# A change to a kernel

A Trainium2 kernel in raw Bass. Each change is traced through the code before it is run; then its result is given, and at the end why.

## The inputs

From the reference program:

~~~python
D_MODEL = 1024
BATCH = 1
SEQ = 256
DEPTH = 1
DEC_BATCH = 8
DEC_SEQ = 1
PAST_LEN = 2048
PAGE_SIZE = 128
A_HEADS = 8
HEAD_DIM = 64
A_WIDTH = A_HEADS * HEAD_DIM
PATTERNS = ((128, 1), (512, 4), (2048, 16))
MAX_WINDOW = 2048
BLOCK = 128
NUM_BUCKETS = 32
MAX_DISTANCE = 2048
SCALE = HEAD_DIM ** -0.5
NEG = -1e30
R_HEADS = 8
R_HEAD = 64
R_WIDTH = R_HEADS * R_HEAD
DECAY_LORA = 64
AAA_LORA = 64
GATE_LORA = 128
GN_EPS = 64e-5
N_RWKV_COLS = 3 * R_WIDTH + DECAY_LORA + AAA_LORA + GATE_LORA
N_IN_COLS = 3 * A_WIDTH + N_RWKV_COLS + 2 * D_MODEL
N_EXPERTS = 32
TOP_K = 4
D_EXPERT = D_MODEL
SWIGLU_LIMIT = 7.0
SWIGLU_ALPHA = 1.702
MOE_BLOCK = 128
RMS_EPS = 1e-6
kernel_name = 'dilated_rwkv7_moe_hybrid_step'
_drawn_inputs = setup_inputs
def setup_inputs(seed: int = 0) -> dict:
    key = jax.random.key(seed)
    ks = iter(jax.random.split(key, 40))
    nrm = lambda shape, scale: jax.random.normal(next(ks), shape, jnp.float32) * scale
    wbuf = min(MAX_WINDOW, PAST_LEN)
    L = DEPTH
    return {
        'x_prompt': nrm((BATCH, SEQ, D_MODEL), 1.0),
        'x_sample': nrm((DEC_BATCH, DEC_SEQ, D_MODEL), 1.0),
        'cache_k': nrm((L, DEC_BATCH, wbuf, A_HEADS, HEAD_DIM), 1.0),
        'cache_v': nrm((L, DEC_BATCH, wbuf, A_HEADS, HEAD_DIM), 1.0),
        'state_wkv': nrm((L, DEC_BATCH, R_HEADS, R_HEAD, R_HEAD), 0.3),
        'state_shift': nrm((L, DEC_BATCH, N_RWKV_COLS), 1.0),
        'rel_bias': nrm((NUM_BUCKETS, A_HEADS), 0.3),
        'ln1': 1.0 + nrm((L, D_MODEL), 0.01),
        'w_in': nrm((L, D_MODEL, N_IN_COLS), D_MODEL ** -0.5),
        'rwkv_mu': jax.random.uniform(next(ks), (L, N_RWKV_COLS), jnp.float32),
        'w0': jax.random.uniform(next(ks), (L, R_WIDTH), jnp.float32, -4.0, 1.0),
        'w_decay_up': nrm((L, DECAY_LORA, R_WIDTH), 0.5 * DECAY_LORA ** -0.5),
        'a0': nrm((L, R_WIDTH), 0.1),
        'w_a_up': nrm((L, AAA_LORA, R_WIDTH), AAA_LORA ** -0.5),
        'w_g_up': nrm((L, GATE_LORA, R_WIDTH), GATE_LORA ** -0.5),
        'k_k': 0.85 + nrm((L, R_WIDTH), 0.05),
        'k_a': 1.0 + nrm((L, R_WIDTH), 0.05),
        'r_k': nrm((L, R_HEADS, R_HEAD), 0.1),
        'gn_w': 1.0 + nrm((L, R_WIDTH), 0.01),
        'gn_b': nrm((L, R_WIDTH), 0.01),
        'w_branch_a': nrm((L, A_WIDTH, D_MODEL), A_WIDTH ** -0.5),
        'w_branch_b': nrm((L, R_WIDTH, D_MODEL), R_WIDTH ** -0.5),
        'w_out': nrm((L, D_MODEL, D_MODEL), D_MODEL ** -0.5),
        'ln2': 1.0 + nrm((L, D_MODEL), 0.01),
        'w_router': nrm((L, D_MODEL, N_EXPERTS), D_MODEL ** -0.5),
        'b_router': nrm((L, N_EXPERTS), 0.01),
        'w_gate_up': nrm((L, N_EXPERTS, D_MODEL, 2 * D_EXPERT), D_MODEL ** -0.5),
        'b_gate_up': nrm((L, N_EXPERTS, 2 * D_EXPERT), 0.01),
        'w_down': nrm((L, N_EXPERTS, D_EXPERT, D_MODEL), D_EXPERT ** -0.5),
        'b_down': nrm((L, N_EXPERTS, D_MODEL), 0.01),
        'ln_f': 1.0 + nrm((D_MODEL,), 0.01),
    }
def setup_inputs(seed=0):
    import zlib
    import numpy as np
    out = dict(_drawn_inputs(seed))
    spreads = {}
    factors = {'ln1': 2.77,
     'gn_w': 21.521,
     'gn_b': 36.812,
     'b_gate_up': 23.156,
     'b_down': 64.0,
     'ln_f': 166.049,
     'ln2': 4.089,
     'b_router': 4.273}
    for name, (base, spread) in spreads.items():
        noise = np.random.default_rng([zlib.crc32(name.encode()), seed]).standard_normal(out[name].shape)
        drawn = base * np.exp(spread * noise) if base else spread * noise
        out[name] = __import__('jax').numpy.asarray(drawn.astype(out[name].dtype))
    for name, factor in factors.items():
        out[name] = (out[name] * factor).astype(out[name].dtype)
    return out
~~~

## The kernel

This version passes the check below. Parts that the changes do not touch are left out, as marked.

~~~python
import concourse.bass as bass
from concourse import mybir
from contextlib import ExitStack
import numpy as np
F32 = mybir.dt.float32
I32 = mybir.dt.int32
ALU = mybir.AluOpType
ACT = mybir.ActivationFunctionType
AX = mybir.AxisListType
D = 1024
S = 256
NB = 8
T = S + NB
ROWS = [128, 128, NB]
NM = len(ROWS)
KD = D // 128
H = 8
# ... lines 18 to 24 left out
NE = 32
FE = 1024
SLOT = 64
OWN = NB
FREE = SLOT - OWN
PASSES = -(-S // FREE)
# ... lines 31 to 38 left out
P_LN1, P_MU, P_W0, P_A0, P_KK, P_KA, P_RK, P_GW, P_GB, P_N = 0, 8, 22, 26, 30, 34, 38, 42, 46, 50
CONSTS = (("ident", 128), ("ones", 128), ("slots", 128), ("idstack", 64), ("quad", 72), ("head_sum", 128), ("head_mean", 128),
          ("lo8", 128), ("up8", 128), ("up16", 128), ("up32", 128), ("strict", 128), ("incl", 128), ("neg_incl", 128), ("before", 128))
# ... lines 42 to 47 stand in the diff
    same = lambda n: p // n == c // n
    m = {
        "ident": p == c, "ones": p >= 0 * c, "head_sum": same(64), "head_mean": same(64) / 64.0,
        "lo8": same(8) & (c < p), "up8": same(8) & (p < c), "up16": same(16) & ~same(8) & (p < c),
        "up32": same(32) & ~same(16) & (p < c), "strict": same(32) & (p < c), "incl": same(32) & (p <= c),
        "neg_incl": -1.0 * (same(32) & (p <= c)), "before": p < c, "slots": 0 * p + np.where(c % SLOT < OWN, -0.5, c % SLOT - OWN + 1),
# ... lines 54 to 64 left out
    def count(d):
# ... lines 66 to 69 left out
    for dist, rows in ((dist_p, H), (dist_s, NB * H)):
# ... lines 71 to 76 left out
def psum_jobs():
    jobs = ["ln1T"] + [f"hT{m}{g}" for m in range(NM) for g in range(2)]
    pr = lambda first, last: [f"pr{n}" for n in range(first, last + 1)]
# ... lines 80 to 89 left out
    for k in ("A8", "Aub", "Auk", "A2", "A2T", "Brk", "X1T", "A4", "Brb", "X", "XT", "LX", "X2", "X2T", "LX2", "AV", "MT"):
        jobs += [f"{k}{par}" for par in range(2)]
        if k == "A2T":
            jobs += pr(41, 41)
    jobs += [f"HG{par}{m}" for par in range(2) for m in range(2)]
    jobs += [f"{k}{r}" for k in ("Y0", "Rp") for r in range(2)]
    jobs += STATE_JOBS
# ... lines 97 to 105 stand in the diff
MORDER = (2, 0, 1)
GROUPS = range(7)
GC = 6
def build(nc, A, O):
    jobs = psum_jobs()
# ... lines 111 to 118 stand in the diff
        def sem(name):
            return ctx.enter_context(nc.semaphore(name))
        RING = sb("ring", 24576)
        WORK = sb("work", 28600)
        PS = [ctx.enter_context(nc.psum_tensor(f"ps{b}", [128, 512], F32)) for b in range(8)]
        def view(base, off, *dims):
            n = int(np.prod(dims))
            v = base[:, off:off + n]
            if len(dims) > 1:
                names = "abcd"[:len(dims)]
                v = v.rearrange("p (" + " ".join(names) + ") -> p " + " ".join(names),
                                **{k: d for k, d in zip(names[1:], dims[1:])})
            return v
# ... lines 132 to 137 left out
        C = {n: view(WORK, at, w) for (n, w), at in zip(CONSTS, starts)}
# ... lines 139 to 188 left out
        mixT = view(WORK, 17576, KD, T)
# ... lines 190 to 220 left out
        natB = view(RING, 20480 + 3072, 2, 512)
        aA, aAT, aL1T, aL2T, aAuk, aBrk, aBrb, aA2, aA2T, aI, aIm = arr
        AV = aL1T
        HG = view(RING, 1024 * 10, 2, 2, 4, 128)
        TT = view(RING, 0, NCH, 4, 64)
        Zc = view(RING, 1024 * 4, NCH, 4, 64)
        stc = [view(RING, 1024 * 8 + 256 * i, 4, 64) for i in range(NCH)]
# ... lines 228 to 234 stand in the diff
        UNIT = [view(RING, 4096 * 5, 4096), view(RING, 4096 * 2, 4096), view(RING, 4096 * 3, 4096), view(WORK, KEPT, 4096),
                view(WORK, 13256, 4096), view(RING, 4096 * 4, 4096), view(WORK, 24504, 4096), view(RING, 0, 4096),
                view(RING, 4096, 4096), view(WORK, 4616, 4096)]
        acc = view(WORK, 4616, NM, D)
# ... lines 239 to 246 left out
        eps2, sq2, rs2, lss2, most, thr, marks = [kept(n) for n in (1, 3, 3, 1, 1, PASSES, PASSES)]
# ... lines 248 to 250 left out
        h2 = view(WORK, 10184, NM, D)
        h2T = view(WORK, 17576, KD, T)
        ln2b = view(WORK, 20448, D)
# ... lines 254 to 267 left out
        sqh = place(2, 2)
# ... lines 269 to 283 left out
        XG = place(2, 4, 2, SLOT)
        actT = place(4, 128)
        yS = place(512)
        selg = place(2, 128)
        lgT = sg[:, 0:264]
        place = places(12232, 13256)
        selgT_e = [place(256), selgT]
        selg_e = [selg, place(2, 128)]
# ... lines 292 to 295 left out
        full = [sem(f"bank{b}_full") for b in range(8)]
        evac = [sem(f"bank{b}_evacuated") for b in range(8)]
        SEM = {}
        def S_(name):
            if name not in SEM:
                SEM[name] = sem(name)
            return SEM[name]
        def take(eng, job):
            eng.wait_ge(full[bank[job]], turn[job])
        def after(eng, *names):
            for job in names:
                eng.wait_ge(evac[bank[job]], turn[job])
        def psum(job, *dims, parts=128):
            return view(PS[bank[job]], 0, *dims)[:parts]
        class Chain:
# ... lines 311 to 316 left out
            def free(self, ins, job):
                ins.then_inc(evac[bank[job]], 1)
                self.eng.wait_ge(evac[bank[job]], turn[job])
            def ready(self, ins, name, n=1):
                ins.then_inc(S_(name), 1)
                self.eng.wait_ge(S_(name), n)
# ... lines 323 to 328 left out
        def _(sp):
            def load(dst, src, name):
                sp.dma_start(dst, src).then_inc(S_(name), 16)
            def wait_pe(job):
                sp.wait_ge(full[bank[job]], turn[job])
# ... lines 334 to 339 left out
            def load_win(i, part=""):
                c0, n = {"": (0, 768), "a": (0, 384), "b": (384, 384), "but last": (0, 640)}[part]
                src = A["w_in"][0, :, GROUPS[i] * 768 + c0:GROUPS[i] * 768 + c0 + n].rearrange("(k p) n -> p k n", p=128)
# ... lines 343 to 361 left out
            def load_cached(dst, src, b, name):
                for t, n, first, step in cuts:
                    rows = src[0, b, first:first + step * (n - 1) + 1:step].rearrange("s h d -> s (h d)")
# ... lines 365 to 374 left out
            sp.wait_ge(S_("pool_early"), 1)
# ... lines 376 to 379 left out
            sp.wait_ge(S_("st_qn"), 16)
# ... lines 381 to 393 left out
            for m in range(2):
                sp.dma_start(O["pk"][0, 0, m * 128:(m + 1) * 128].rearrange("s h d -> s (h d)"), kn[:, m, :]).then_inc(S_("st_out"), 16)
            sp.dma_start(O["sk"][0, :, 0].rearrange("b h d -> b (h d)"), kn[:NB, 2, :]).then_inc(S_("st_out"), 16)
            for b in range(4, NB):
                sp.wait_ge(S_("s_red"), b - 3)
# ... lines 399 to 401 left out
            for m in range(2):
                sp.dma_start(O["pv"][0, 0, m * 128:(m + 1) * 128].rearrange("s h d -> s (h d)"), vn[:, m, :]).then_inc(S_("st_out"), 16)
            sp.dma_start(O["sv"][0, :, 0].rearrange("b h d -> b (h d)"), vn[:NB, 2, :]).then_inc(S_("st_out"), 16)
            wait_pe("pr17")
            load_win(4)
            for v in range(4):
                sp.wait_ge(S_("s_red"), v + 5)
# ... lines 409 to 420 left out
            load(last_win, A["w_in"][0, :, 41 * 128:42 * 128].rearrange("(k p) n -> p k n", p=128), "ld_win_1")
            wait_pe("s7")
            sp.wait_ge(S_("st_sv"), 16)
            for vh in range(2):
                for b in range(NB):
# ... lines 426 to 436 stand in the diff
                        if n == 3:
# ... lines 438 to 461 stand in the diff
                for g in range(2):
                    sp.wait_ge(S_("y"), 2 * m + g + 1)
                    sp.dma_start(O["yp"][0, m * 128:(m + 1) * 128, g * 512:(g + 1) * 512], acc[:, m, g * 512:(g + 1) * 512]).then_inc(S_("st_y"), 16)
            sp.wait_ge(S_("st_y"), 16 * 4)
        @block.scalar
        def _(act):
            A_ = Chain(act, "act_step")
            def evacuate(job, dst, src, func=ACT.Copy, **kw):
                take(act, job)
                A_.free(nc.scalar.activation(dst, src, func, **kw), job)
# ... lines 472 to 480 left out
            for m in range(NM):
# ... lines 482 to 484 left out
                for c in range(4):
                    ins = nc.scalar.activation(hT[:, 4 + c, m * 128:m * 128 + n], psum(job, 4, n)[:, c], ACT.Copy,
                                               scale=parT[:, P_LN1 + 4 + c:P_LN1 + 5 + c])
# ... lines 488 to 611 left out
            A_(nc.scalar.activation(lss[:1], eps[:1], ACT.Sqrt))
            evacuate("wkv", wkvn[:64], psum("wkv", 4, 128, parts=64))
            for c in range(4):
                after(act, f"mu{c}")
                A_.ready(nc.scalar.activation(e4w[:, c, :], YT[:, c, :], ACT.Square), "y_sq", c + 1)
            for c in range(4):
# ... lines 618 to 651 stand in the diff
                m = MORDER[i]
                n = ROWS[m]
                act.wait_ge(S_("sel_r"), i + 1)
                A_.ready(nc.scalar.activation(rexp[:n, m, :], lgt[:n, m, 0:NE], ACT.Exp, bias=ngm[:n, m:m + 1]), "r_exp", i + 1)
            route_exp(0)
            route_exp(1)
            evacuate("lo1", lgT[:, 128 + NB:256 + NB], psum("lo1", 128))
            act.wait_ge(S_("gate_s_full"), 1)
# ... lines 660 to 669 stand in the diff
                    A_(nc.scalar.activation(XG[:, h_, :, e_, 0:OWN], h2T[:, 4 * h_:4 * h_ + 4, S:T], ACT.Copy))
            gathered(0, 1, BX)
            act.wait_ge(S_("gateT_full"), 1)
            A_(nc.scalar.activation(selgT[0:NE], PS[BX][0:NE, 0:256], ACT.Copy))
            nc.scalar.activation(selgT[64:64 + NE], PS[BX][0:NE, 0:256], ACT.Copy).then_inc(S_("selgT_out"), 1)
            act.wait_ge(S_("npass"), 1)
            nc.scalar.activation(lss2[:1], lss2[:1], ACT.Copy).then_inc(S_("y_out"), 1)
            passes = act.value_load(npass[0:1, 0:1], min_val=1, max_val=PASSES)
            def sigmoid(it):
                act.wait_ge(S_("gt"), it + 1)
                nc.scalar.activation(sg, gt, ACT.Sigmoid, scale=ALPHA).then_inc(S_("sg"), 1)
            def act_transposed(it):
                act.wait_ge(S_("actT_full"), it + 1)
                nc.scalar.activation(actT, PS[BX][:, :].rearrange("p (c s) -> p c s", c=4), ACT.Copy).then_inc(S_("actT_out"), 1)
            def expert_rows(it, used):
                act.wait_ge(S_("samp_out"), it + 1)
                act.wait_ge(S_("unit_used"), used)
                nc.scalar.activation(yS, PS[BY][:, :], ACT.Copy).then_inc(S_("y_out"), 1)
            def table(func, count):
                nc.scalar.activation(lss2[:1], eps2[:1], func).then_inc(S_("table"), 1)
                act.wait_ge(S_("table"), count)
# ... lines 691 to 704 stand in the diff
                    table(ACT.Sqrt, pr * 2 + 2)
                    expert_rows(pr * 2 + 1, pr * 12 + 22)
            for m in range(2):
# ... lines 708 to 715 stand in the diff
                    A_.ready(nc.scalar.activation(rss, PS[BX][:, 0:1], ACT.Sqrt, bias=eps2, scale=1.0 / D), "samp_rms", 1)
            for g in (1, 0):
                act.wait_ge(S_("y_samp"), 2 - g)
                if g:
                    act.wait_ge(S_("samp_rs"), 1)
                    A_(nc.scalar.activation(accs[64:64 + NB], accs[64:64 + NB], ACT.Copy, scale=rss[64:64 + NB]))
# ... lines 722 to 724 left out
        def _(pool):
            G_ = Chain(pool, "pool_step")
            pool.wait_ge(full[bank["hT21"]], turn["hT21"])
# ... lines 728 to 734 left out
            for a in range(8):
                pool.dma_start(B3[a * 16:a * 16 + 16, :, 128:384],
                               bass.AP(bvec_d.tensor, 127 + a * (NREL - 16), [[NREL - 1, 16], [BROWS * NREL, H], [1, 256]])).then_inc(S_("bias_rows"), 16)
# ... lines 738 to 750 left out
            pool.wait_ge(full[bank["s7"]], turn["s7"])
# ... lines 752 to 781 left out
            def load(dst, src, name):
                pool.dma_start(dst, src).then_inc(S_(name), 16)
# ... lines 784 to 792 left out
            pool.wait_ge(S_("mix"), KD)
# ... lines 794 to 801 left out
            pool.wait_ge(full[bank["ht21"]], turn["ht21"])
# ... lines 803 to 806 left out
            rows = [slice(g * 64, g * 64 + NB) for g in range(2)]
# ... lines 808 to 812 left out
        def _(dve):
# ... lines 814 to 848 left out
            def reduce_b(b):
                dve.wait_ge(S_("pool_prod"), b + 1)
                src = Kb[b % 4].rearrange("p t (h d) -> p t h d", h=H)
# ... lines 852 to 914 left out
            src, dst = scanX, scanY
            for i, reach in enumerate((1, 2, 4, 8, 16)):
                ins = tt(dst[:, :, CH:2 * CH], src[:, :, CH:2 * CH], src[:, :, CH - reach:2 * CH - reach], ALU.add)
                V.ready(ins, "scan_done", 1) if i == 4 else V(ins)
                src, dst = dst, src
# ... lines 920 to 969 left out
            rows = lambda t, pr: t[:, pr].rearrange("p m h t -> p (m h) t")
# ... lines 971 to 1075 left out
            def residual(m, halves=(0, 1)):
                n = ROWS[m]
                a = lambda g: acc[:n, m, g * 512:(g + 1) * 512]
                x = lambda g: h2[:n, m, g * 512:(g + 1) * 512]
                if m == 2:
                    take(dve, "wo2")
                    for j in range(4):
                        ins = tt(a(j % 2), PS[bank["wo2"]][32 * j:32 * j + n, :], x(j % 2) if j < 2 else a(j % 2), ALU.add)
                        V.free(ins, "wo2") if j == 3 else V(ins)
                else:
                    for g in halves:
                        take(dve, f"wo{m}{g}")
                        V.free(tt(a(g), psum(f"wo{m}{g}", 512, parts=n), x(g), ALU.add), f"wo{m}{g}")
            def norm2(i):
                m = MORDER[i]
# ... lines 1091 to 1100 stand in the diff
            def route(i):
                m = MORDER[i]
                n = ROWS[m]
                take(dve, f"ro{m}")
                V.free(tt(lgt[:n, m, 0:NE], psum(f"ro{m}", NE, parts=n), brow_r[:n], ALU.add), f"ro{m}")
                V(v.max(max8[:n, m, :], lgt[:n, m, :]))
                V(v.match_replace(rep[:n, m, :], max8[:n, m, :], lgt[:n, m, :], NEG))
# ... lines 1108 to 1122 stand in the diff
                n = ROWS[m]
                dve.wait_ge(S_("r_exp"), i + 1)
                V(tt(gate[:n, m, :], rexp[:n, m, :], selr[:n, m, :], ALU.mult))
# ... lines 1126 to 1133 stand in the diff
            V.free(v.tensor_copy(h2T[:, 4:KD, 128:256], psum("ht11", 4, 128)), "ht11")
            gates(0)
            route(2)
            dve.wait_ge(S_("gate_s_full"), 1)
            dve.wait_ge(S_("gate_s_out"), 2)
            for q in (0, 64):
                V(v.tensor_copy(gsamp[q:q + NB, 0:NE], PS[BX][q:q + NB, 64:64 + NE]))
            take(dve, "rk")
            for m in range(2):
                V(v.scalar_tensor_tensor(posx[:, m, 0:NE], psum("rk", 3, NE)[:, m, :], 1.0, selr[:, m, :], ALU.add, ALU.mult))
            V.ready(tt(sel, bc(C["slots"].rearrange("p (e s) -> p e s", e=2), 1, 2), bc(posx[:, :, 0:2], 3, SLOT), ALU.is_equal), "sel", 1)
            V.free(v.tensor_reduce(most, psum("rk", 3, NE)[:, 2, :], AX.X, ALU.max), "rk")
# ... lines 1146 to 1157 left out
            def activate(it, used):
                dve.wait_ge(S_("unit_used"), used)
                v.tensor_scalar(gt, PS[BG][:, :], LIMIT, None, ALU.min).then_inc(S_("gt"), 1)
                v.tensor_scalar(up, PS[BU][:, :], LIMIT, -LIMIT, ALU.min, ALU.max).then_inc(S_("up"), 1)
                dve.wait_ge(S_("gt"), it + 1)
                dve.wait_ge(S_("up"), it + 1)
                v.scalar_tensor_tensor(up, up, 1.0, gt, ALU.add, ALU.mult).then_inc(S_("upgt"), 1)
# ... lines 1165 to 1170 left out
            def sample_rows(it):
                dve.wait_ge(S_("y_out"), it + 2)
                dve.wait_ge(S_("samp_out"), it + 1)
                v.scalar_tensor_tensor(accs, yS, gsamp[:, bass.ds(it, 1)], accs, ALU.mult, ALU.add).then_inc(S_("samp_out"), 1)
            with dve.Fori(0, passes) as p:
                with dve.Fori(0, NE // 2) as pair:
# ... lines 1177 to 1183 stand in the diff
                    pick_bias(1, ex0 + 1)
                    for e_ in range(2):
                        for m in range(2):
                            v.tensor_scalar(selg_e[e_][:, m, :], C["slots"], posx[:, m, bass.ds(it0 + e_, 1)],
                                            gate[:, m, bass.ds(ex0 + e_, 1)], ALU.is_equal, ALU.mult).then_inc(S_("selg"), 1)
                    activate(it0, pr * 12 + 14)
                    pick_bias(0, ex0 + 2)
                    it1 = dve.snap(it0 + 1)
                    activate(it1, pr * 12 + 18)
                    sample_rows(it0)
                    sample_rows(it1)
            last = dve.snap(passes * NE)
            dve.wait_ge(S_("samp_out"), last + 1)
# ... lines 1197 to 1204 stand in the diff
                 .then_inc(S_("y"), 1)
            dve.wait_ge(S_("ld_lnf"), 16)
            sum_squares(0)
            dve.wait_ge(S_("rms3"), 1)
            V(v.reciprocal(rs2[:, 0:1], rs2[:, 0:1]))
# ... lines 1210 to 1219 left out
        def _(pe):
            mm = nc.tensor.matmul
            def give(job):
                if turn[job] > 1:
                    pe.wait_ge(evac[bank[job]], turn[job] - 1)
            def done(ins, job):
                ins.then_inc(full[bank[job]], 1)
            def transposes(job, pieces, width, parts=128):
                give(job)
                for n, src in enumerate(pieces):
                    rows = src.shape[0]
                    last = nc.tensor.transpose(PS[bank[job]][:parts, n * width:n * width + rows], src, C["ident"][:rows, :rows])
# ... lines 1232 to 1367 left out
            pe.wait_ge(S_("rk"), 1)
# ... lines 1369 to 1378 left out
            half = lambda r: slice(r * 64, r * 64 + 64)
# ... lines 1380 to 1504 left out
            def late_piece(d, first):
                def between(h):
                    if h % 2 and h // 2 + first < 4:
                        branch("ma", d, wa, oaT, [h // 2 + first])
# ... lines 1509 to 1530 left out
            pe.sem_inc(S_("unit_used"), 2)
# ... lines 1532 to 1538 left out
            for c in range(4):
                pe.wait_ge(S_("obT"), c + 1)
                if c == 2:
                    after(pe, "ma7")
                    pe.sem_inc(S_("unit_used"), 1)
                if c == 3:
                    pe.sem_inc(S_("unit_used"), 2)
                for d in range(KD):
                    if c == 0:
                        give(f"mb{d}")
# ... lines 1549 to 1572 stand in the diff
                    rows = slice(32 * (k % 4), 32 * (k % 4) + NE)
                    last = mm(PS[bank[job]][rows, at:at + n], wr[:, k, :], h2T[:, k, token:token + n], start=k < 4, stop=k >= 4)
                return last
            def gate_scores(m, at):
                n = ROWS[m]
                give(f"ro{m}")
                done(mm(psum(f"ro{m}", NE, parts=n), lgT[:, at:at + n], C["quad"][:, 32:32 + NE], start=True, stop=True), f"ro{m}")
            def bank_free(b):
                pe.wait_ge(evac[b], max(turn[j] for j in jobs if bank[j] == b))
            def open_sum(m, g):
                bank_free(BA[m][g])
                return mm(PS[BA[m][g]][:, :], C["ident"], acc[:, m, g * 512:(g + 1) * 512], start=True, stop=False)
# ... lines 1585 to 1616 stand in the diff
            logits("lo1", 0, 128, 128, range(0, 4))
            open_sum(0, 1)
            after(pe, "ht11")
            done(logits("lo1", 0, 128, 128, range(4, KD)), "lo1")
            give("rk")
            rk = psum("rk", 3, NE)
# ... lines 1623 to 1629 left out
            bank_free(BX)
            nc.tensor.transpose(PS[BX][0:NE, 0:NB], gate[:NB, 2, :], C["ident"][:NB, :NB])
            for g in range(2):
                last = mm(PS[BX][g * 64:g * 64 + 64, 64:64 + NE], C["idstack"][0:NB, 0:64], gate[:NB, 2, :], start=True, stop=True)
            last.then_inc(S_("gate_s_full"), 1)
            pe.wait_ge(S_("samp_x"), 2)
            open_sum(1, 1).then_inc(S_("unit_used"), 1)
# ... lines 1637 to 1644 stand in the diff
                last.then_inc(S_("xg_full"), 1)
            def bias(count, pick, ebias):
                pe.wait_ge(S_("pick"), count)
                for i, g in ((0, 0), (1, 1), (0, 1), (1, 0)):
                    q = slice((2 * i + g) * NE, (2 * i + g + 1) * NE)
                    mm(PS[(BG, BU)[i]][g * 64:g * 64 + 64, :], pick[q, :], ebias[q, :], start=True, stop=False)
# ... lines 1651 to 1665 left out
            pe.wait_ge(S_("xgT_out"), 1)
            pe.wait_ge(S_("gate"), 3)
            for m in range(2):
                last = nc.tensor.transpose(PS[BX][0:NE, m * 128:(m + 1) * 128], gate[:, m, :], C["ident"])
            last.then_inc(S_("gateT_full"), 1)
            pe.sem_inc(S_("actT_out"), 1)
            def combine(selgT_ready, y_ready, selgT):
                pe.wait_ge(S_("selgT_out"), selgT_ready)
                pe.wait_ge(S_("y_out"), y_ready)
                for m in range(2):
# ... lines 1676 to 1698 stand in the diff
                            last = mm(PS[bnk][g * 64:g * 64 + 64, :], lhs,
# ... lines 1700 to 1705 stand in the diff
                    last = nc.tensor.transpose(PS[BX][:, c * 128:(c + 1) * 128], up[:, c:512:4], C["ident"])
                last.then_inc(S_("actT_full"), 1)
            def down(i, e_, landed, ks=range(KD)):
# ... lines 1709 to 1715 stand in the diff
                        last = mm(PS[BY][g * 64:g * 64 + 64, :], lhs, UNIT[n % HOMES][:, w0:w0 + 512], start=k == 0, stop=k == KD - 1)
                    if k % 4 == 3:
                        last.then_inc(S_("unit_used"), 1)
# ... lines 1719 to 1728 stand in the diff
                gate_up(i, 1, pr, landed)
                pe.wait_ge(S_("selgT_out"), pr + 2)
                down(i, 0, landed, range(0, 4))
# ... lines 1732 to 1744 stand in the diff
            pe.wait_ge(S_("selgT_out"), pe.snap(passes * (NE // 2)) + 1)
            pe.wait_ge(S_("y_out"), end + 1)
            for m in range(2):
                for g in range(2):
                    q = slice(g * 64, g * 64 + 64)
                    mm(PS[BA[m][g]][:, :], selgT[q, m * 128:(m + 1) * 128], yS[q, :], start=False, stop=True)\
# ... lines 1751 to 1761 left out
def kernel(**inputs):
# ... lines 1763 to 1767 left out
    A = {n[3:]: nc.dram_tensor(n, a.shape, mybir.dt.from_np(a.dtype), kind="ExternalInput").ap() for n, a in arrays.items()}
# ... lines 1769 to 1772 left out
~~~

## The check

Each version is built for the chip and then run in the instruction-level simulator with its race detector on. The run must end, and the outputs must be finite and agree with the reference within bounds. A version can fail by a data race, a semaphore race, a deadlock, NaN or inf, wrong values, a read of memory that it has not written, or a refusal by the build. The simulator fills memory that was never written with NaN and refuses most reads of bytes that still belong to an earlier tile.

## Change 1, to the kernel above

~~~diff
--- before.py
+++ after.py
@@ -42,6 +42,7 @@
 KEPT = 520
 EARLY = 1672
 HOMES = 10
+SPLIT = (10, 11, 12)
 def shape_constants():
     p = np.arange(128)[:, None]
     c = np.arange(128)[None, :]
@@ -97,9 +98,9 @@
     jobs += ["wkv", "sy"]
     jobs += [f"mu{c}" for c in range(4)] + [f"va{c}" for c in range(4)] + [f"ma{d}" for d in LATE_BRANCH]
     jobs += [f"mb{d}" for d in range(KD)]
-    jobs += ["wo00", "wo2", "wo01", "ht20", "ht21", "wo10", "ht00", "ht01", "wo11", "lo0", "ro2", "ro0", "ht10", "ht11", "lo1", "ro1"]
-    jobs += ["rk"]
     return jobs
+LAST_JOBS = (("wo00", 0), ("wo10", 1), ("wo2", 2), ("wo01", 3), ("ht20", 4), ("ht21", 5), ("los", 6), ("ro2", 7), ("wo11", 0), ("ht00", 4),
+             ("ht01", 5), ("lo0", 6), ("ro0", 7), ("ht10", 0), ("ht11", 4), ("lo1", 6), ("ro1", 7), ("rk", 5))
 STATE_JOBS = ["ma0", "TZ0", "TZ1", "TZ2", "TZ3", "ma1", "st1", "yt1", "st2", "yt2", "ma2", "st3", "yt3", "ma3",
               "TZ4", "TZ5", "TZ6", "TZ7", "yt4", "st4", "st5", "yt7", "yt5", "st6", "yt6", "st7"]
 LATE_BRANCH = range(4, 8)
@@ -111,8 +112,13 @@
     assert len(set(jobs)) == len(jobs)
     bank = {j: n % 8 for n, j in enumerate(jobs)}
     turn = {j: n // 8 + 1 for n, j in enumerate(jobs)}
+    first_last = len(jobs)
+    for j, b in LAST_JOBS:
+        bank[j] = (first_last + b) % 8
+        turn[j] = 1 + sum(bank[other] == bank[j] for other in jobs)
+        jobs.append(j)
     BG, BU, BY, BX = [bank[j] for j in ("lo1", "ro1", "rk", "ht10")]
-    BA = ((bank["ro2"], bank["ro0"]), (bank["lo0"], bank["ht11"]))
+    BA = ((bank["wo2"], bank["wo01"]), (bank["wo10"], bank["ht11"]))
     with ExitStack() as ctx:
         def sb(name, n, dt=F32, parts=128):
             return ctx.enter_context(nc.sbuf_tensor(name, [parts, n], dt))
@@ -228,7 +234,7 @@
         wkvn = view(WORK, 20744, 4, 128)
         wa = view(RING, 12288, 4, D)
         wb = view(RING, 16384, 4, D)
-        wo = view(RING, 0, KD, D)
+        wo = [view(RING, 4096 * g, KD, 512) for g in range(2)]
         YT = view(WORK, 20744 + 6176, 4, T)
         e4w = view(WORK, 20744 + 4096, 4, T)
         dtmp = view(WORK, 20744 + 1024, NCH, 4, 64)
@@ -426,11 +432,12 @@
                     p0 = vh * 64 + b * H
                     load(svec[p0:p0 + H], sv_d[b].rearrange("x (h d) -> h x d", h=H), "ld_svec")
             after(sp, "st7")
-            load(wo, A["w_out"][0].rearrange("(k p) n -> p k n", p=128), "ld_wo")
+            for g in range(2):
+                load(wo[g], A["w_out"][0, :, g * 512:(g + 1) * 512].rearrange("(k p) n -> p k n", p=128), "ld_wo")
             sp.wait_ge(S_("ld_ysn"), 16)
             wgu = A["w_gate_up"][0]
             wdn = A["w_down"][0]
-            def load_pairs(count, first, used, least=1):
+            def load_pairs(count, first, used, halves, least=1):
                 for i in range(count):
                     for x in range(12):
                         n = 12 * i + x
@@ -438,24 +445,29 @@
                             sp.wait_ge(S_("ld_acc"), 48)
                             sp.wait_ge(S_("ld_ln2"), 16)
                             sp.wait_ge(S_("ld_router"), 48)
+                        j, u = 2 * i + (x // 4 if x < 8 else (x - 8) // 2), (x % 4 if x < 8 else x % 2)
+                        rows, per = (wgu, 2) if x < 8 else (wdn, 4)
+                        src = rows[bass.ds(first + j, 1), u * per * 128:(u + 1) * per * 128, :]
+                        if n in SPLIT:
+                            parts = src.rearrange("a (p h j) n -> p h (a j n)", h=2, j=per // 2)
+                            sp.wait_ge(S_("half_used"), halves + SPLIT.index(n) + 1)
+                            sp.dma_start(UNIT[n % HOMES][:, 0:2048], parts[:, 0]).then_inc(S_("ld_half"), 16)
+                            sp.wait_ge(S_("unit_used"), used + n + 1)
+                            sp.dma_start(UNIT[n % HOMES][:, 2048:4096], parts[:, 1]).then_inc(S_(f"ld_u{n % HOMES}"), 16)
+                            continue
                         sp.wait_ge(S_("unit_used"), used + max(n + 1, least))
-                        if x < 8:
-                            j, u = 2 * i + x // 4, x % 4
-                            src = wgu[bass.ds(first + j, 1), u * 256:(u + 1) * 256, :].rearrange("a (p j) n -> p (a j n)", j=2)
-                        else:
-                            j, u = 2 * i + (x - 8) // 2, x % 2
-                            src = wdn[bass.ds(first + j, 1), u * 512:(u + 1) * 512, :].rearrange("a (p j) n -> p (a j n)", j=4)
+                        src = src.rearrange("a (p j) n -> p (a j n)", j=per)
                         sp.dma_start(UNIT[n % HOMES], src).then_inc(S_(f"ld_u{n % HOMES}"), 16)
             with sp.Fori(0, 3) as t:
-                load_pairs(5, sp.snap(t * 10), sp.snap(t * 60))
-            load_pairs(1, 30, 180)
+                load_pairs(5, sp.snap(t * 10), sp.snap(t * 60), sp.snap(t * 3))
+            load_pairs(1, 30, 180, 9)
             sp.wait_ge(S_("npass"), 1)
             passes = sp.value_load(npass[0:1, 0:1], min_val=1, max_val=PASSES)
             with sp.If(passes > 1):
                 with sp.Fori(1, passes) as p:
                     with sp.Fori(0, 3) as t:
-                        load_pairs(5, sp.snap(t * 10), sp.snap(p * (6 * NE) + t * 60), HOMES)
-                    load_pairs(1, 30, sp.snap(p * (6 * NE) + 180))
+                        load_pairs(5, sp.snap(t * 10), sp.snap(p * (6 * NE) + t * 60), sp.snap(p * 12 + t * 3), HOMES)
+                    load_pairs(1, 30, sp.snap(p * (6 * NE) + 180), sp.snap(p * 12 + 9))
             sp.wait_ge(S_("unit_used"), sp.snap(passes * (6 * NE) + (HOMES + 183 - 6 * NE)))
             load(lnfb, A["ln_f"].unsqueeze(0).broadcast_to([128, D]), "ld_lnf")
             for m in range(2):
@@ -618,34 +630,38 @@
                 evacuate(f"va{c}", e4w[:, c, :], psum(f"va{c}", T), ACT.Sqrt, bias=gn_eps)
             act.dma_start(O["pwkv"][0, 0].rearrange("(c a) v k -> v c a k", a=2),
                           wkvn[:64].rearrange("p c (a k) -> p c a k", a=2)).then_inc(S_("st_out"), 16)
+            def first_square(m):
+                after(act, f"wo{m}0")
+                A_.ready(nc.scalar.activation(h2[:, m, 0:512], acc[:, m, 0:512], ACT.Square, accum_out=sqh[:, m, 0:1]), "sq_half", m + 1)
             def rms2(i):
                 m = MORDER[i]
                 n = ROWS[m]
-                if m == 1:
-                    after(act, "wo10")
-                    A_.ready(nc.scalar.activation(h2[:, m, 0:512], acc[:, m, 0:512], ACT.Square, accum_out=sqh[:, 0, 0:1]), "sq_first", 1)
-                    after(act, "wo11")
+                if m != 2:
+                    after(act, f"wo{m}1")
                     A_(nc.scalar.activation(h2[:, m, 512:D], acc[:, m, 512:D], ACT.Square, accum_out=sq2[:, m:m + 1]))
-                    act.wait_ge(S_("ms_first"), 1)
-                    A_.ready(nc.scalar.activation(rs2[:, m:m + 1], sq2[:, m:m + 1], ACT.Sqrt, bias=sqh[:, 0, 1:2], scale=1.0 / D), "rms2", i + 1)
+                    act.wait_ge(S_("sq_sum"), m + 1)
+                    A_.ready(nc.scalar.activation(rs2[:, m:m + 1], sq2[:, m:m + 1], ACT.Sqrt, bias=sqh[:, m, 1:2], scale=1.0 / D), "rms2", i + 1)
                     return
-                after(act, "wo2" if m == 2 else "wo01")
+                after(act, "wo2")
                 A_(nc.scalar.activation(h2[:n, m, :], acc[:n, m, :], ACT.Square, accum_out=sq2[:n, m:m + 1]))
                 A_.ready(nc.scalar.activation(rs2[:n, m:m + 1], sq2[:n, m:m + 1], ACT.Sqrt, bias=eps2[:n], scale=1.0 / D), "rms2", i + 1)
             def h2_T(m):
                 for g in range(2 if m != 1 else 1):
                     evacuate(f"ht{m}{g}", h2T[:, 4 * g:4 * g + 4, m * 128:m * 128 + ROWS[m]], psum(f"ht{m}{g}", 4, ROWS[m]))
             act.wait_ge(S_("st_out"), 16 * 7)
+            first_square(0)
+            first_square(1)
             rms2(0)
             act.wait_ge(S_("moe_zero"), 1)
             act.wait_ge(S_("h2"), 1)
             for g in range(2):
                 A_.ready(nc.scalar.activation(accs[g * 64:g * 64 + NB], acc[:NB, 2, g * 512:(g + 1) * 512], ACT.Copy), "samp_x", g + 1)
+            h2_T(2)
             rms2(1)
-            h2_T(2)
+            evacuate("los", lgT[:, 128:128 + NB], psum("los", NB))
             h2_T(0)
-            evacuate("lo0", lgT[:, 0:128 + NB], psum("lo0", 128 + NB))
             rms2(2)
+            evacuate("lo0", lgT[:, 0:128], psum("lo0", 128))
             A_(nc.scalar.activation(lss2[:1], eps2[:1], ACT.Exp))
             h2_T(1)
             def route_exp(i):
@@ -660,10 +676,10 @@
             for g in range(2):
                 nc.scalar.activation(gsT[g * 64:g * 64 + NE], PS[BX][0:NE, 0:NB], ACT.Copy).then_inc(S_("gate_s_out"), 1)
             route_exp(2)
-            def gathered(half, count, b):
+            def gathered(half, count, b, c=slice(0, 4)):
                 act.wait_ge(S_("xg_full"), count)
-                nc.scalar.activation(XG[:, half, :, :, OWN:SLOT],
-                                     PS[b][:, :].rearrange("p (c e s) -> p c e s", c=4, e=2)[:, :, :, OWN:SLOT], ACT.Copy)\
+                nc.scalar.activation(XG[:, half, c, :, OWN:SLOT],
+                                     PS[b][:, :].rearrange("p (c e s) -> p c e s", c=4, e=2)[:, c, :, OWN:SLOT], ACT.Copy)\
                   .then_inc(S_("xgT_out"), 1)
             for h_ in range(2):
                 for e_ in range(2):
@@ -691,14 +707,15 @@
             with act.Fori(0, passes) as p:
                 with act.Fori(0, NE // 2) as pair:
                     pr = act.snap(p * (NE // 2) + pair)
-                    gathered(1, pr * 2 + 2, BY)
+                    gathered(1, pr * 3 + 2, BY, slice(0, 2))
+                    gathered(1, pr * 3 + 3, BY, slice(2, 4))
                     table(ACT.Sigmoid, pr * 2 + 1)
                     sigmoid(pr * 2)
+                    act_transposed(pr * 2)
                     act.wait_ge(S_("selgT_full"), pr + 1)
                     nc.scalar.activation(selgT_e[0], PS[BY][:, 0:256], ACT.Copy)
                     nc.scalar.activation(selgT_e[1], PS[BY][:, 256:512], ACT.Copy).then_inc(S_("selgT_out"), 1)
-                    act_transposed(pr * 2)
-                    gathered(0, pr * 2 + 3, BX)
+                    gathered(0, pr * 3 + 4, BX)
                     sigmoid(pr * 2 + 1)
                     expert_rows(pr * 2, pr * 12 + 20)
                     act_transposed(pr * 2 + 1)
@@ -708,8 +725,8 @@
                 for g in range(2):
                     act.wait_ge(S_("cmb_full"), 2 * m + g + 1)
                     A_.ready(nc.scalar.activation(h2[:, m, g * 512:(g + 1) * 512], PS[BA[m][g]][:, :], ACT.Square,
-                                                  accum_out=sqh[:, m, 0:1] if g == 0 else sq2[:, m:m + 1]), "sq_half", 2 * m + g + 1)
-                act.wait_ge(S_("sq_sum"), m + 1)
+                                                  accum_out=sqh[:, m, 0:1] if g == 0 else sq2[:, m:m + 1]), "sq_half", 2 * m + g + 3)
+                act.wait_ge(S_("sq_sum"), m + 3)
                 A_.ready(nc.scalar.activation(rs2[:, m:m + 1], sq2[:, m:m + 1], ACT.Sqrt, bias=sqh[:, m, 1:2], scale=1.0 / D), "rms3", m + 1)
                 if m == 0:
                     act.wait_ge(S_("samp_ms"), 1)
@@ -1091,10 +1108,10 @@
                 n = ROWS[m]
                 dve.wait_ge(S_("rms2"), i + 1)
                 V(v.reciprocal(rs2[:n, m:m + 1], rs2[:n, m:m + 1]))
-                if m == 1:
+                if m != 2:
                     for g in range(2):
                         q = slice(g * 512, (g + 1) * 512)
-                        V.ready(v.scalar_tensor_tensor(h2[:, m, q], acc[:, m, q], rs2[:, m:m + 1], ln2b[:, q], ALU.mult, ALU.mult), "h2", i + 1 + g)
+                        V.ready(v.scalar_tensor_tensor(h2[:, m, q], acc[:, m, q], rs2[:, m:m + 1], ln2b[:, q], ALU.mult, ALU.mult), "h2", 2 * i + g)
                     return
                 V.ready(v.scalar_tensor_tensor(h2[:n, m, :], acc[:n, m, :], rs2[:n, m:m + 1], ln2b[:n], ALU.mult, ALU.mult),
                         "h2", i + 1)
@@ -1108,15 +1125,20 @@
                 V(v.tensor_scalar(ngm[:n, m:m + 1], max8[:n, m, 4:5], -1.0, None, ALU.mult))
                 V.ready(v.tensor_scalar(selr[:n, m, :], rep[:n, m, 0:NE], NEG, None, ALU.is_equal), "sel_r", i + 1)
             dve.wait_ge(S_("ld_acc"), 48)
+            def first_mean(m):
+                dve.wait_ge(S_("sq_half"), m + 1)
+                V.ready(v.tensor_scalar(sqh[:, m, 1:2], sqh[:, m, 0:1], 1.0 / D, 1e-6, ALU.mult, ALU.add), "sq_sum", m + 1)
             residual(0, (0,))
+            residual(1, (0,))
+            first_mean(0)
+            first_mean(1)
             residual(2)
             dve.wait_ge(S_("ld_ln2"), 16)
             norm2(0)
             residual(0, (1,))
             norm2(1)
-            residual(1, (0,))
-            dve.wait_ge(S_("sq_first"), 1)
-            V.ready(v.tensor_scalar(sqh[:, 0, 1:2], sqh[:, 0, 0:1], 1.0 / D, 1e-6, ALU.mult, ALU.add), "ms_first", 1)
+            dve.wait_ge(S_("ld_router"), 48)
+            route(0)
             residual(1, (1,))
             def gates(i):
                 m = MORDER[i]
@@ -1126,8 +1148,6 @@
                 V(v.tensor_reduce(gsum[:n, m:m + 1], gate[:n, m, :], AX.X, ALU.add))
                 V(v.reciprocal(gsum[:n, m:m + 1], gsum[:n, m:m + 1]))
                 V.ready(v.tensor_scalar(gate[:n, m, :], gate[:n, m, :], gsum[:n, m:m + 1], None, ALU.mult), "gate", i + 1)
-            dve.wait_ge(S_("ld_router"), 48)
-            route(0)
             norm2(2)
             route(1)
             take(dve, "ht11")
@@ -1177,7 +1197,7 @@
                     pr = dve.snap(p * (NE // 2) + pair)
                     it0 = dve.snap(pr * 2)
                     ex0 = dve.snap(pair * 2)
-                    dve.wait_ge(S_("xg_full"), it0 + 2)
+                    dve.wait_ge(S_("xg_full"), pr * 3 + 3)
                     for n in range(4):
                         v.tensor_scalar(sel[:, n // 2, n % 2, :], C["slots"][:, 0:SLOT], posx[:, n // 2, bass.ds(it0 + 2 + n % 2, 1)], None,
                                         ALU.is_equal).then_inc(S_("sel_next"), 1)
@@ -1197,8 +1217,8 @@
             V(tt(gt, accs, accs, ALU.mult))
             V.ready(v.tensor_reduce(sqs, gt, AX.X, ALU.add), "samp_sq", 1)
             def sum_squares(m):
-                dve.wait_ge(S_("sq_half"), 2 * m + 1)
-                V.ready(v.tensor_scalar(sqh[:, m, 1:2], sqh[:, m, 0:1], 1.0 / D, 1e-6, ALU.mult, ALU.add), "sq_sum", m + 1)
+                dve.wait_ge(S_("sq_half"), 2 * m + 3)
+                V.ready(v.tensor_scalar(sqh[:, m, 1:2], sqh[:, m, 0:1], 1.0 / D, 1e-6, ALU.mult, ALU.add), "sq_sum", m + 3)
             def norm3(m, g):
                 a = acc[:, m, g * 512:(g + 1) * 512]
                 v.scalar_tensor_tensor(a, PS[BA[m][g]][:, :], rs2[:, m:m + 1], lnfb[:, g * 512:(g + 1) * 512], ALU.mult, ALU.mult)\
@@ -1549,24 +1569,24 @@
                     last = mm(psum(f"mb{d}", T), wb[:, c, d * 128:(d + 1) * 128], YT[:, c, :], start=c == 0, stop=c == 3)
                     if c == 3:
                         done(last, f"mb{d}")
-            pe.wait_ge(S_("ld_wo"), 16)
-            def out_projection(m, g, between=None):
+            pe.wait_ge(S_("ld_wo"), 32)
+            def out_projection(m, g, between={}):
                 job = f"wo{m}{g}"
                 give(job)
                 for k in range(KD):
-                    if between and k == 6:
-                        between()
+                    if k in between:
+                        between[k]()
                     if job == "wo00":
                         pe.wait_ge(S_("mix"), k + 1)
                     last = mm(psum(job, 512), mixT[:, k, m * 128:m * 128 + 128],
-                              wo[:, k, g * 512:(g + 1) * 512], start=k == 0, stop=k == KD - 1)
+                              wo[g][:, k, :], start=k == 0, stop=k == KD - 1)
                 done(last, job)
             def half(rows, u, j):
                 return rows[:, u * 256 + j:u * 256 + 256:2]
             def h2_T(i):
                 m = MORDER[i]
                 for g in range(2):
-                    pe.wait_ge(S_("h2"), i + 1 + (g if m == 1 else 0))
+                    pe.wait_ge(S_("h2"), 2 * i + g if i else 1)
                     transposes(f"ht{m}{g}", [half(h2[:ROWS[m], m, :], 2 * g + c // 2, c % 2) for c in range(4)], ROWS[m])
             def logits(job, at, n, token, ks=range(KD)):
                 for k in ks:
@@ -1585,32 +1605,38 @@
             out_projection(0, 0)
             after(pe, "mb7")
             pe.sem_inc(S_("unit_used"), 2)
+            out_projection(1, 0)
             give("wo2")
             for k in range(4):
                 for j in range(4):
                     kk, g = 2 * k + j // 2, j % 2
-                    last = mm(PS[bank["wo2"]][32 * j:32 * j + NB, :], mixT[:, kk, S:T], wo[:, kk, g * 512:(g + 1) * 512],
+                    last = mm(PS[bank["wo2"]][32 * j:32 * j + NB, :], mixT[:, kk, S:T], wo[g][:, kk, :],
                               start=k == 0, stop=k == 3)
             done(last, "wo2")
-            out_projection(0, 1)
+            def first_half_read():
+                after(pe, "wo2")
+                pe.sem_inc(S_("unit_used"), 1)
+            def sample_logits():
+                pe.wait_ge(S_("ld_router"), 48)
+                after(pe, "ht20", "ht21")
+                give("los")
+                done(logits("los", 0, NB, S), "los")
+            def sample_scores():
+                after(pe, "los")
+                gate_scores(2, 128)
+            out_projection(0, 1, {4: first_half_read})
             h2_T(0)
-            out_projection(1, 0)
-            h2_T(1)
-            def first_logits():
-                pe.wait_ge(S_("ld_router"), 48)
-                after(pe, "ht20", "ht21", "ht00", "ht01")
-                give("lo0")
-                logits("lo0", 128, NB, S)
-                done(logits("lo0", 0, 128, 0), "lo0")
-            out_projection(1, 1, first_logits)
-            after(pe, "lo0")
-            gate_scores(2, 128)
-            gate_scores(0, 0)
+            out_projection(1, 1, {2: sample_logits, 4: lambda: h2_T(1), 5: sample_scores})
+            after(pe, "ht00", "ht01")
+            give("lo0")
+            done(logits("lo0", 0, 128, 0), "lo0")
             after(pe, "wo10")
             open_sum(1, 0)
-            after(pe, "wo10", "wo11")
-            pe.sem_inc(S_("unit_used"), 2)
+            after(pe, "wo11")
+            pe.sem_inc(S_("unit_used"), 1)
             open_sum(0, 0)
+            after(pe, "lo0")
+            gate_scores(0, 0)
             h2_T(2)
             after(pe, "ht10")
             give("lo1")
@@ -1637,8 +1663,8 @@
             pe.wait_ge(S_("sel_r"), 3)
             mm(rk[:, 1, :], C["before"], selr[:, 1, :], start=False, stop=False)
             done(mm(rk[:, 2, :], C["ones"], selr[:, 1, :], start=False, stop=True), "rk")
-            def gather(half, b):
-                for c in range(4):
+            def gather(half, b, cs=range(4)):
+                for c in cs:
                     for m in range(2):
                         last = mm(PS[b][:, c * 128:(c + 1) * 128], h2[:, m, half * 512 + (c // 2) * 256 + c % 2:half * 512 + (c // 2 + 1) * 256:2],
                                   sel[:, m].rearrange("p e s -> p (e s)"), start=m == 0, stop=m == 1)
@@ -1676,23 +1702,34 @@
                     for g in range(2):
                         q = slice(g * 64, g * 64 + 64)
                         mm(PS[BA[m][g]][:, :], selgT[q, m * 128:(m + 1) * 128], yS[q, :], start=False, stop=False)
+            def unit_landed(n, landed):
+                if n % 60 in SPLIT:
+                    pe.wait_ge(S_("ld_half"), landed[2] + 16 * (n // 60 * len(SPLIT) + SPLIT.index(n % 60) + 1))
+                pe.wait_ge(S_(f"ld_u{n % HOMES}"), landed[n % HOMES >= 2] + 16 * (n // HOMES + 1))
             def gate_up(i, e_, pr, landed):
                 for k in range(KD):
                     if e_ and k == 2:
                         act_T(pr * 2 + 1)
                     if e_ and k == 4:
+                        pe.wait_ge(S_("selg"), pr * 4 + 4)
+                        for n in range(4):
+                            last = nc.tensor.transpose(PS[BY][:, n * 128:(n + 1) * 128], selg_e[n // 2][:, n % 2, :], C["ident"])
+                        last.then_inc(S_("selgT_full"), 1)
+                    if e_ and k == 6:
                         pe.wait_ge(S_("actT_out"), pr * 2 + 2)
                         pe.wait_ge(S_("sel_next"), pr * 4 + 4)
                         gather(0, BX)
                     if e_ == 0 and k == 2:
                         pe.wait_ge(S_("y_out"), pr * 2 + 1)
                         pe.wait_ge(S_("samp_out"), pr * 2 + 1)
-                        gather(1, BY)
-                    if e_ == 0 and k % 4 == 0:
-                        pe.wait_ge(S_("xgT_out"), pr * 2 + 1 + k // 4)
+                        gather(1, BY, (0, 1))
+                    if e_ == 0 and k in (0, 4, 6):
+                        pe.wait_ge(S_("xgT_out"), pr * 3 + (1, 2, 3)[max(0, k // 2 - 1)])
+                    if e_ == 0 and k == 4:
+                        gather(1, BY, (2, 3))
                     n, w0 = 12 * i + 4 * e_ + k // 2, (k % 2) * 2048
                     if k % 2 == 0:
-                        pe.wait_ge(S_(f"ld_u{n % HOMES}"), landed[n % HOMES >= 2] + 16 * (n // HOMES + 1))
+                        unit_landed(n, landed)
                     lhs = XG[:, k // 4, k % 4, e_, :]
                     for bnk, base in ((BG, 0), (BU, 1024)):
                         for g in range(2):
@@ -1700,6 +1737,8 @@
                                       UNIT[n % HOMES][:, w0 + base + g * 512:w0 + base + (g + 1) * 512], start=False, stop=k == KD - 1)
                     if k % 2:
                         last.then_inc(S_("unit_used"), 1)
+                    elif n % 60 < len(SPLIT):
+                        last.then_inc(S_("half_used"), 1)
             def act_T(count):
                 pe.wait_ge(S_("act"), count)
                 for c in range(4):
@@ -1709,7 +1748,7 @@
                 for k in ks:
                     n = 12 * i + 8 + 2 * e_ + k // 4
                     if k % 4 == 0:
-                        pe.wait_ge(S_(f"ld_u{n % HOMES}"), landed[n % HOMES >= 2] + 16 * (n // HOMES + 1))
+                        unit_landed(n, landed)
                     lhs = actT[:, k % 4, (k // 4) * 64:(k // 4) * 64 + 64]
                     for g in range(2):
                         w0 = (k % 4) * 1024 + g * 512
@@ -1719,10 +1758,6 @@
             def expert_pair(i, pr, landed):
                 gate_up(i, 0, pr, landed)
                 combine(pr + 1, pr * 2 + 1, selgT_e[1])
-                pe.wait_ge(S_("selg"), pr * 4 + 4)
-                for n in range(4):
-                    last = nc.tensor.transpose(PS[BY][:, n * 128:(n + 1) * 128], selg_e[n // 2][:, n % 2, :], C["ident"])
-                last.then_inc(S_("selgT_full"), 1)
                 pe.wait_ge(S_("up"), pr * 2 + 1)
                 pe.wait_ge(S_("ld_ebias"), 64)
                 bias(pr * 2 + 2, pick_e[1], ebias)
@@ -1732,13 +1767,13 @@
                 pe.wait_ge(S_("up"), pr * 2 + 2)
                 bias(pr * 2 + 3, pick_e[0], ebias)
                 down(i, 0, landed, range(4, KD))
-                pe.wait_ge(S_("xgT_out"), pr * 2 + 3)
+                pe.wait_ge(S_("xgT_out"), pr * 3 + 4)
                 act_T(pr * 2 + 2)
                 combine(pr + 2, pr * 2 + 2, selgT_e[0])
                 pe.wait_ge(S_("actT_out"), pr * 2 + 3)
                 down(i, 1, landed)
             with pe.Fori(0, passes) as p:
-                landed = [pe.snap(p * 320), pe.snap(p * 304)]
+                landed = [pe.snap(p * 320), pe.snap(p * 304), pe.snap(p * 176)]
                 for i in range(NE // 2):
                     expert_pair(i, pe.snap(p * (NE // 2) + i), landed)
             end = pe.snap(passes * NE)
~~~

### Trace

1. The hunks in order.
- `SPLIT = (10, 11, 12)` is added.
- The tail jobs get a hand-set bank through `LAST_JOBS`; a new job `los` appears; `BA` is remapped.
- `wo` becomes two 4096-column halves in `RING`, loaded by two DMAs on `ld_wo`.
- `load_pairs` gains `halves`. Units 10, 11 and 12 of each 60 load as two half DMAs, gated by `half_used` and announced on `ld_half` and `ld_u{home}`.
- Scalar: `first_square`, a reordered `rms2`/`h2_T`/`los`/`lo0`, `gathered` with a `c` slice, `xg_full` counts of 3 per pair, and the `selgT` copies after `act_transposed`.
- Scalar and vector tails: `sq_half` and `sq_sum` are offset by 2.
- Vector: `h2` counts become 1, 2..3, 4..5; `first_mean` is added and `route(0)` moves earlier.
- Tensor: projections are reordered with a `between` dict, `gather(1, BY)` is split, the `selgT` transposes move to `e_ == 1, k == 4`, and `unit_landed` and `landed[2]` are added.

2. Banks, relative to `first_last`: bank 0 holds wo00, wo11, ht10; 1 wo10; 2 wo2; 3 wo01; 4 ht20, ht00, ht11; 5 ht21, ht01, rk; 6 los, lo0, lo1; 7 ro2, ro0, ro1. The turn is one plus the earlier jobs in the bank, so `give` asks for exactly the predecessor's evacuation. BG, BU, BY, BX are 6, 7, 5, 0 and BA is ((2, 3), (1, 4)), so all eight are distinct. `open_sum(1, 0)` needs wo10, `open_sum(0, 0)` needs wo2, `open_sum(0, 1)` needs wo01 and `open_sum(1, 1)` needs ht11, each enforced by `bank_free`. PE issue order agrees with the turns in every bank.

3. Does the new tail order deadlock? DVE does wo00, wo10, then waits `sq_half` 1 and 2. ACT's two `first_square` calls need only those evacuations. DVE then takes wo2; ACT `rms2(0)` follows; `norm2(0)` gives `h2` 1. PE passes wo01 (its k == 4 callback needs wo2 evacuated) and ht20/ht21. ACT evacuates these, then `rms2(1)` needs wo01, which DVE frees before `norm2(1)`. PE inside wo11 issues `los` at k=2, ht00/ht01 at k=4 on `h2` 2 and 3, and ro2 at k=5 after ACT evacuates `los`. DVE `route(0)` takes ro2 before wo11; ro2 needs nothing from wo11. ACT `rms2(2)` then gets wo11 and `sq_sum` 2. No cycle.

4. `mixT` and `h2T` both start at WORK 17576. Could ACT overwrite columns that wo11 still reads? Both views are (KD, T). ht20/ht21 write tokens 256..263, read last by wo2. ht00/ht01 write 0..127, read last by wo01. wo11 reads 128..255, written only after ht10, which PE issues after wo11. The columns are disjoint.

5. Statistics. `h2` reaches 1, 3, 5; PE waits for 1, then `2 * i + g`, which is 2, 3, 4, 5. `sq_half` reaches 2 early, then 3..6; `sum_squares` waits 3 and 5. `sq_sum` is 1, 2, then 3, 4, matching ACT's `m + 3`. The squares overwrite an `h2` half only after `residual` read it as `x`, since ACT waits for that job's evacuation.

6. Home grants: 2, 1, 2, 2, then `first_half_read` 1, after wo11 1, `open_sum(1, 1)` 1, giving 10. The eighth opens home 7, RING 0..4095, which is `wo[0]`; its last reader is wo2, and wo2 is evacuated. The ninth opens home 8, RING 4096..8191, `wo[1]`, after wo11. Correct.

7. Gather counts. Before the loop `xg_full` and `xgT_out` are 1. In pair 0 PE gathers c 0,1 (count 2), at k=4 waits `xgT_out` 2 and gathers c 2,3 (count 3), at k=6 waits 3, and at `e_ == 1, k == 6` gathers half 0 (count 4). ACT waits 2, 3, 4. Pair 7 gives 23, 24, 25; pair 15 gives 47, 48, 49. The index `(1, 2, 3)[max(0, k // 2 - 1)]` yields 1, 2, 3 at k = 0, 4, 6. The k=4 wait also keeps PE off BY while ACT reads it. DVE rewrites `sel` only after `pr * 3 + 3`, when both half-1 gathers are done.

8. `selgT` at `e_ == 1, k == 4`: BY was emptied by `xgT_out` `pr*3+3`. ACT copies it after `act_transposed`, whose `act_T` PE issued at k=2. `down(i, 0)` waits `selgT_out` `pr + 2` before writing BY. `gather(0, BX)` at k=6 waits `actT_out` `pr*2+2`, so BX is free. `combine` with both `selgT_e` buffers precedes the rewrite in PE order. It closes.

9. Split bytes: for `wdn`, row = 4p + 2h + j, so h=0 gives columns 0..2047, as in the unsplit layout; for `wgu`, row = 2p + h. Unit 10 takes home 0, whose first 2048 columns are read by unit 0's even k; `half_used` rides on that last matmul. Per pass `half_used` grows by 12 (i = 0, 5, 10, 15), matching `p * 12` and 9; `ld_half` grows by 16 × 11 = 176. Unit 190 waits `9 + 1` DMAs. The numbers agree.

10. Can `ld_half` be met by the wrong increments? SP issues `sp.dma_start(UNIT[n % HOMES][:, 0:2048], parts[:, 0]).then_inc(S_("ld_half"), 16)` for n=10 after `half_used` 1, then waits `unit_used` 11 and issues the second half on `ld_u0`. Unit 11 follows on `half_used` 2 and unit 12 on 3. Those come from PE in `gate_up(0, 0)` at k = 0, 2, 4. PE first waits on `ld_half` in `down(0, 1)`, much later. No instruction waits for half 10 before half 11 or 12 is issued, so three DMAs may be in flight on one semaphore.

11. PE for unit 10 waits `ld_half` >= 16, for unit 11 >= 32. The 16 can be made of early engine increments of halves 10, 11 and 12. The Trainium skill on DMA says this exactly: two DMAs in flight that share a semaphore let the wait pass before the first has landed, and completion is not FIFO per issuing engine. Does the second wait, `ld_u0` >= 32, rescue it? That semaphore counts the second-half DMA, a separate transfer; the skill orders a semaphore write after earlier writes of the same SDMA engine, which is a hardware detail of equal spraying and does not make the `ld_half` wait itself unique. Only the 48 wait for unit 12 is a full total. `ld_u{home}`, by contrast, has one transfer outstanding at a time, and `ld_wo` is awaited at its total of 32.

12. Ranking. Banks, tail order, grants, gathers and split layout hold. The remaining fault is the partial wait on `ld_half`, met first at unit 10 of pair 0 and present on every schedule as an ordering gap. A checker that treats transfers of one queue as completing in order could let it through, which is the main doubt. The forecast is a semaphore race.

Verdict before the run: it fails with a semaphore race (chance of passing: 36 in 100).

### Result

The version failed with a semaphore race.

~~~text
SemaphoreRace: PE (I-5657) waits for semaphore $165 ld_half >= 16, which can be met by SP (I-306) (incremented it to 16) and also by SP (I-340) (incremented it to 48): on hardware the wait may pass after either.
~~~

## Trying a fix

Step 11 found this fault. In the message, PE waits for `ld_half >= 16`; SP's I-306 makes 16, likely unit 10's half, and I-340 makes 48, likely unit 12's. Both halves can share `ld_u{home}`, awaited at their joint total, with no further semaphore.

~~~diff
--- before.py
+++ after.py
@@ -452,5 +452,5 @@
                             parts = src.rearrange("a (p h j) n -> p h (a j n)", h=2, j=per // 2)
                             sp.wait_ge(S_("half_used"), halves + SPLIT.index(n) + 1)
-                            sp.dma_start(UNIT[n % HOMES][:, 0:2048], parts[:, 0]).then_inc(S_("ld_half"), 16)
+                            sp.dma_start(UNIT[n % HOMES][:, 0:2048], parts[:, 0]).then_inc(S_(f"ld_u{n % HOMES}"), 16)
                             sp.wait_ge(S_("unit_used"), used + n + 1)
                             sp.dma_start(UNIT[n % HOMES][:, 2048:4096], parts[:, 1]).then_inc(S_(f"ld_u{n % HOMES}"), 16)
@@ -1704,7 +1704,7 @@
                         mm(PS[BA[m][g]][:, :], selgT[q, m * 128:(m + 1) * 128], yS[q, :], start=False, stop=False)
             def unit_landed(n, landed):
-                if n % 60 in SPLIT:
-                    pe.wait_ge(S_("ld_half"), landed[2] + 16 * (n // 60 * len(SPLIT) + SPLIT.index(n % 60) + 1))
-                pe.wait_ge(S_(f"ld_u{n % HOMES}"), landed[n % HOMES >= 2] + 16 * (n // HOMES + 1))
+                home, load = n % HOMES, n // HOMES
+                split = (load + 5) // 6 if home < len(SPLIT) else 0
+                pe.wait_ge(S_(f"ld_u{home}"), landed[min(2, max(0, home - 1))] + 16 * (load + 1 + split))
             def gate_up(i, e_, pr, landed):
                 for k in range(KD):
@@ -1774,5 +1774,5 @@
                 down(i, 1, landed)
             with pe.Fori(0, passes) as p:
-                landed = [pe.snap(p * 320), pe.snap(p * 304), pe.snap(p * 176)]
+                landed = [pe.snap(p * 384), pe.snap(p * 352), pe.snap(p * 304)]
                 for i in range(NE // 2):
                     expert_pair(i, pe.snap(p * (NE // 2) + i), landed)
~~~

Unit 10 now waits for 48 on `ld_u0`: unit 0 and both halves. Its first half is issued after `half_used`, hence after PE's wait for unit 0, and unit 20 after PE has used unit 10, so no wait can be met by an uncounted increment. Per pass homes 0 and 1 gain 24 DMAs, home 2 gains 22 and the rest 19. The risk is a wait on `ld_u` in a left-out line or a second hidden fault; a pass is likely. Chance of passing: 84 in 100.

The patched version passed the check.

The pass bears out the cause and the recount: PE now waits for the joint total of both halves, 48 on `ld_u0` for unit 10. This cures the fault and keeps the split loads, their early issue on `half_used`, and their overlap; PE already waited for both halves. The link from instruction numbers to units is likely, not printed. The patched version was not run on a chip.

## Why change 1 failed

A partial total on a semaphore that several DMAs in flight share does not say which has landed; the Trainium skill on DMA gives the rule. Before the change, each home had one load in flight on its own semaphore.

Chip harm is unclear: the second half's increments come after earlier writes of each SDMA engine, so that wait covers half 10 if both halves use the same engines. The lowered patterns are not printed.

The trace in hindsight. Steps 10 and 11 decided it, and they hold: up to three DMAs in flight on one semaphore, with 16 and 32 only partial totals. The counts of step 9 recheck: 12 `half_used` and 11 first-half transfers (176) per pass. The result settles step 12's doubt that the checker might trust queue order: for these increments on one semaphore it does not. Whether the second-half wait protects the chip, raised in step 11, stays open. The deadlock and gather steps rest partly on left-out lines, but the patched version keeps that code and passed.

To carry over. When a change announces several DMAs on one shared semaphore, check for every wait that each increment it does not count is ordered after the wait, or after the increments that it counts. Where neither holds, the wait is a semaphore race, even if the issue order is fixed.
